# A change to a kernel

A Trainium2 kernel in Tile. Each change is traced through the code before it is run; then its result is given, and at the end why.

## The inputs

From the reference program:

~~~python
D_MODEL = 1024
BATCH = 1
SEQ = 128
DEPTH = 1
DEC_BATCH = 1
DEC_SEQ = 512
PAST_LEN = 128
GRID_W = 64
D_HYENA = 1024
N_HEADS = 16
HEAD_DIM = 64
D_ATTN = N_HEADS * HEAD_DIM
WIN_ROWS_MAX = 8
WIN_COLS = 16
FILTER_EMB = 33
FILTER_BANDS = (FILTER_EMB - 1) // 2
FILTER_HIDDEN = 64
DECAY_TARGET = 1e-2
FAST_DECAY_PCT = 0.3
SLOW_DECAY_PCT = 1.5
MIN_DECAY = math.log(DECAY_TARGET) / SLOW_DECAY_PCT
MAX_DECAY = math.log(DECAY_TARGET) / FAST_DECAY_PCT
DECAY_SHIFT = 0.05
LN_EPS = 1e-5
ALPHA = (2.0 * DEPTH) ** 0.25
BETA = (8.0 * DEPTH) ** -0.25
D_IN = 4 * D_HYENA + 4 * D_ATTN + 2 * D_MODEL
NEG_INF = -1e30
kernel_name = "hyena_natten_gated_deepnorm_step"
_drawn_inputs = setup_inputs
def setup_inputs(seed: int = 0) -> dict:
    key = jax.random.key(seed)
    ks = jax.random.split(key, 24)
    def nrm(k, shape, s):
        return jax.random.normal(k, shape, jnp.float32) * s
    return {
        "x_prompt": nrm(ks[0], (BATCH, SEQ, D_MODEL), 1.0),
        "x_sample": nrm(ks[1], (DEC_BATCH, DEC_SEQ, D_MODEL), 1.0),
        "c": nrm(ks[2], (DEC_BATCH, D_MODEL), 1.0),
        "cache_k": nrm(ks[3], (DEC_BATCH, DEPTH, PAST_LEN, N_HEADS, HEAD_DIM), 1.0),
        "cache_v": nrm(ks[4], (DEC_BATCH, DEPTH, PAST_LEN, N_HEADS, HEAD_DIM), 1.0),
        "c_ctx": nrm(ks[5], (D_MODEL,), 1.0),
        "w_ada": nrm(ks[6], (DEPTH, D_MODEL, 3 * D_MODEL), 0.5 * D_MODEL ** -0.5),
        "b_ada": nrm(ks[7], (DEPTH, 3 * D_MODEL), 0.02),
        "w_in": nrm(ks[8], (DEPTH, D_MODEL, D_IN), D_MODEL ** -0.5),
        "conv_w": nrm(ks[9], (DEPTH, 3, 3 * D_HYENA), 0.5),
        "conv_b": nrm(ks[10], (DEPTH, 3 * D_HYENA), 0.02),
        "filt_w1": nrm(ks[11], (DEPTH, FILTER_EMB, FILTER_HIDDEN), FILTER_EMB ** -0.5),
        "filt_b1": nrm(ks[12], (DEPTH, FILTER_HIDDEN), 0.1),
        "filt_w2": nrm(ks[13], (DEPTH, FILTER_HIDDEN, FILTER_HIDDEN), FILTER_HIDDEN ** -0.5),
        "filt_b2": nrm(ks[14], (DEPTH, FILTER_HIDDEN), 0.1),
        "filt_w3": nrm(ks[15], (DEPTH, FILTER_HIDDEN, 2 * D_HYENA), 0.1 * FILTER_HIDDEN ** -0.5),
        "filt_freq": 1.0 + nrm(ks[16], (DEPTH, 2, FILTER_HIDDEN), 0.1),
        "hyena_d": nrm(ks[17], (DEPTH, D_HYENA), 0.5),
        "rpb": nrm(ks[18], (DEPTH, N_HEADS, 2 * WIN_ROWS_MAX - 1, 2 * WIN_COLS - 1), 0.1),
        "w_bh": nrm(ks[19], (DEPTH, D_HYENA, D_MODEL), BETA * D_HYENA ** -0.5),
        "w_ba": nrm(ks[20], (DEPTH, D_ATTN, D_MODEL), BETA * D_ATTN ** -0.5),
        "w_out": nrm(ks[21], (DEPTH, D_MODEL, D_MODEL), BETA * D_MODEL ** -0.5),
        "ln_g": 1.0 + nrm(ks[22], (DEPTH, D_MODEL), 0.01),
        "ln_b": nrm(ks[23], (DEPTH, D_MODEL), 0.01),
    }
def setup_inputs(seed=0):
    import zlib
    import numpy as np
    out = dict(_drawn_inputs(seed))
    spreads = {}
    factors = {'c': 2.863,
     'cache_k': 8.0,
     'cache_v': 8.0,
     'conv_w': 3.017,
     'conv_b': 8.0,
     'filt_w1': 4.364,
     'filt_b1': 8.0,
     'filt_w2': 4.569,
     'filt_b2': 8.0,
     'filt_w3': 4.2,
     'filt_freq': 8.0,
     'hyena_d': 4.01,
     'rpb': 8.0,
     'w_bh': 3.058,
     'w_ba': 4.928,
     'w_out': 2.879,
     'ln_g': 5.65,
     'ln_b': 5.817}
    for name, (base, spread) in spreads.items():
        noise = np.random.default_rng([zlib.crc32(name.encode()), seed]).standard_normal(out[name].shape)
        drawn = base * np.exp(spread * noise) if base else spread * noise
        out[name] = __import__('jax').numpy.asarray(drawn.astype(out[name].dtype))
    for name, factor in factors.items():
        out[name] = (out[name] * factor).astype(out[name].dtype)
    return out
~~~

## The kernel

This version passes the check below. Parts that the changes do not touch are left out, as marked.

~~~python
import math
from contextlib import ExitStack
import numpy as np
import concourse.bass as bass
import concourse.tile as tile
from concourse import mybir
from concourse._compat import with_exitstack
F32 = mybir.dt.float32
F32R = mybir.dt.float32r
AF = mybir.ActivationFunctionType
ALU = mybir.AluOpType
PSUM = bass.MemoryType.PSUM
D = 1024
LP = 128
LS = 512
NK = 8
NT = 640
# ... lines 18 to 27 left out
T_Q, T_K, T_V, T_GA, T_MH, T_MA, T_BH, T_BA, T_WO = 32, 40, 48, 56, 64, 72, 80, 88, 96
# ... lines 29 to 37 left out
def tile_hyena_natten_step(ctx: ExitStack, tc: tile.TileContext, a, o):
    nc = tc.nc
    P = 128
    def f(ap):
        return ap.bitcast(F32)
# ... lines 43 to 46 left out
    pinned = [True]
    last = []
    def load_to(dst, src):
        ins = nc.sync.dma_start(dst, src)
        last[:] = [ins]
        if pinned[0]:
            tc.keep_in_program_order(ins)
    def weave(main, side, n_main, n_side):
        done, taken = 0, 0
        for _ in main:
            done += 1
            while taken * n_main < done * n_side:
                if next(side, StopIteration) is StopIteration:
                    break
                taken += 1
        for _ in side:
            pass
    def now(gen):
        while True:
            try:
                next(gen)
# ... lines 68 to 70 left out
    const = left.enter_context(tc.tile_pool(name="const", bufs=1))
    wp = left.enter_context(tc.tile_pool(name="wp", bufs=2))
    yhp = left.enter_context(tc.tile_pool(name="yhp", bufs=1))
    hp = right.enter_context(tc.tile_pool(name="hp", bufs=1, side="right"))
# ... lines 75 to 83 left out
    def row(pool, tag, name, dt=F32, bufs=NK + 1, n=NT):
        return pool.tile([P, NT + 4 if tag == "yh" else NT], dt, tag=tag, bufs=bufs, name=name)[:, :n]
    out = {"x0": {}}
    dram = ctx.enter_context(tc.tile_pool(name="dram", bufs=1, space=bass.MemoryType.DRAM))
    yh_d, ya_d, mh_d, ma_d, yu_d = (dram.tile([NK, P, NT], F32, tag=t, name=t) for t in ("yh_d", "ya_d", "mh_d", "ma_d", "yu_d"))
    v_d = dram.tile([4, P, 1280], F32, tag="v_d", name="v_d")
    tok_d = dram.tile([16, P, NT], F32, tag="tok_d", name="tok_d")
    def load_pack(i):
        pack = const.tile([P, sum(n for _, n in PACKS[i])], F32, tag=f"pack{i}", name=f"pack{i}")
        load_to(pack[:], a[f"pack{i}"])
# ... lines 94 to 99 left out
    bss = const.tile([P, 2, NK], F32, tag="bss", name="bss")
    class Rows:
        def __init__(self, tag, name):
            self.most = hp.tile([P, NK - 2, NT], F32R, tag=tag, name=name)
# ... lines 104 to 110 left out
    st = const.tile([P, NK, 32], F32, tag="st", name="st")
    early, raws, banks = {}, {}, {}
    def wraw(i):
        raws[i] = wp.tile([P, 1024], F32, tag="raw", name=f"raw{i}")
        load_to(raws[i][:], a["wall"][i])
    def wtile(i, eng=None, dst=None, width=P):
        if i in early:
            return early.pop(i)
        if i not in raws:
            wraw(i)
        if dst is None:
            wh = wp.tile([P, 1024], F32R, tag="wh", name=f"wh{i}")
            wl = wp.tile([P, 1024], F32R, tag="wl", bufs=3, name=f"wl{i}")
            dst = [wh[:]], [wl[:]]
        raw, n = raws.pop(i), 1024 // len(dst[0])
        if eng == "dma":
            (wh,), (wl,) = dst
            nc.scalar.activation(wl, raw[:], AF.Copy, scale=-1.0)
            nc.gpsimd.dma_start(wl, a["wall"][i], accum_op=ALU.add)
            nc.scalar.activation(wh, raw[:], AF.Copy)
        else:
            for j, (wh, wl) in enumerate(zip(*dst)):
                split(wh, wl, raw[:, n * j : n * j + n], eng)
        return [[w[c // n][:, c % n : c % n + width] for c in range(0, 1024, width)] for w in dst]
# ... lines 135 to 138 left out
    def bank(i, ps_pair=None):
        return ps_pair or [acc(f"mm{i}_{hf}") for hf in range(2)]
    def accumulate(ps, w, k, xh, xl, lead=(0, 1, 2)):
        passes = (w[0], xh), (w[0], xl), (w[1], xh)
        for i in lead:
            wt, x = passes[i]
            for hf in range(2):
                nc.tensor.matmul(
                    ps[hf][:, :HALF], wt[k], x[:, hf * HALF : (hf + 1) * HALF],
                    start=(i == 0 and k == 0), stop=(i == lead[2] and k == NK - 1), skip_group_check=True,
                )
    def proj(i, xh=None, xl=None, eng=None, dst=None):
        if i in banks:
            return banks.pop(i)
        w = wtile(i, eng, dst)
        ps = bank(i)
        for k in range(NK):
            accumulate(ps, w, k, xh[k] if xh else hH[:, k], xl[k] if xl else hL[:, k])
            if k < NK - 1:
# ... lines 158 to 165 left out
    def temp(tag, name, bufs=1):
# ... lines 167 to 192 left out
    def hidden_layers():
        hf1 = temp("u", "hf1", 4)[:64]
        yield from sin_layer(64, out["fs1"], out["fw1"][:33], out["zemb"], hf1)
        hf2 = temp("minus", "hf2")[:]
        yield from sin_layer(P, out["fs2"], out["fw2"][:64], hf1, hf2)
# ... lines 198 to 200 left out
    def ada(ch, ps, raw):
        load_to(raw, a["wada"][ch])
        for t in range(2):
            for j in range(4):
                kt = 4 * t + j
                nc.tensor.matmul(
                    ps[32 * j : 32 * j + 32, :], st[:, kt, :], raw[:, P * kt : P * kt + P],
                    start=(t == 0), stop=(t == 1), skip_group_check=True, tile_position=(0, 32 * j),
                )
    def prologue():
# ... lines 211 to 216 left out
        def work(items, ps):
            for item in items.split():
                if item[0] == "w":
                    for _ in range(int(item[1:])):
                        nc.tensor.matmul(ps[:, 256:], hid[:, :P], hid[:, :256], start=True, stop=True, skip_group_check=True)
                else:
                    i, j = int(item[0]), int(item[1])
                    accumulate(banks[i], early[i], j, hH[:, j], hL[:, j], lead=(0, 1, 2) if j < 1 else (0, 2, 1))
        def begin(i, dst=None, ps_pair=None):
            early[i] = wtile(i, dst=dst)
            banks[i] = bank(i, ps_pair)
        def step(n):
            for _ in range(n):
                next(filt, None)
        th0 = const.tile([P, 2 * NK], F32, tag="th0", name="th0")
# ... lines 232 to 238 left out
        nc.vector.tensor_copy(bss[:, 0], out["bss"][:, :NK])
        nc.vector.tensor_scalar_add(bss[:, 1], out["bss"][:, NK:], 1.0)
        for k in range(NK):
# ... lines 242 to 246 left out
            row_ = hwa.tile([P, 2 * P], F32, tag="fb", bufs=2, name=f"row{k}")
            nc.scalar.activation(row_[:], psa[:, : 2 * P], AF.Copy)
            step(layers[k][0])
            xt = row(yhp, "yh", f"xt{k}")
            load_to(xt[:], a["xT"][:, k])
            if k == 0:
                load_pack(1)
                out["zemb"] = temp("u", "zemb", 4)[:33]
                load_to(out["zemb"], a["zemb"])
# ... lines 256 to 281 left out
            elif k == 1:
                w1 = [row(yhp, "yh", f"w1_{i}", F32R)[:, :512] for i in range(4)]
                begin(1, (w1[:2], w1[2:]), (aux("mm1lo"), aux("mm1hi")))
            elif k == 7:
                w9 = hw.tile([P, 2, 1024], F32R, tag="X", name="w9")
                early[9] = wtile(9, dst=([w9[:, 0]], [w9[:, 1]]))
                load_filter(0)
                out["dft"] = hw.tile([P, 2560], F32, tag="F", name="draw")
                for i in range(2):
                    load_to(out["dft"][:, i * 1280 : i * 1280 + 1280], a["dft"][:, i * 1280 : i * 1280 + 1280])
# ... lines 292 to 298 left out
    def dft_consts():
        raw = out["dft"]
        for i in range(4):
            cs = slice(i * 640, i * 640 + 640)
            for ins in split(dftH[:].rearrange("p a b c d -> p (a b c d)")[:, cs], dftL[:].rearrange("p a b c d -> p (a b c d)")[:, cs], raw[:, cs]):
# ... lines 304 to 310 left out
    def load_decay(q, cls):
        pre[q, cls] = hwa.tile([P, 256], F32, tag="dec", bufs=2, name=f"dec{q}_{cls}")
        load_to(pre[q, cls][:], a["decay"][:, q, cls])
    def load_filter(q):
        pre[q] = hwa.tile([P, 512], F32, tag="sd", bufs=2, name=f"w3_{q}")
        load_to(pre[q][:], a["fw3"][:, q])
        load_decay(q, 0)
        load_decay(q, 2)
    def filter_spectrum(q):
# ... lines 320 to 336 left out
        def src(cls):
            ps = aux(f"fl{q}_{cls}")
# ... lines 339 to 344 left out
            sd = hwa.tile([P, 2, 256], F32, tag="fb", bufs=2, name=f"sd{q}_{cls}")
            nc.vector.tensor_tensor(sd[:], two(ps[:]), dec[:].unsqueeze(1).to_broadcast([P, 2, 256]), op=ALU.mult)
            sh = hw.tile([P, 2, 256], F32R, tag="shl", bufs=4, name=f"sh{q}_{cls}")
            sl = hw.tile([P, 2, 256], F32R, tag="shl", bufs=4, name=f"sl{q}_{cls}")
# ... lines 349 to 393 left out
    for i in range(2):
# ... lines 395 to 398 left out
        zss.append(zs)
# ... lines 400 to 408 left out
    def conv_tile(i, dst):
        lo, hi = yield from proj(i, eng="dma")
# ... lines 411 to 425 left out
    def gate_tile(i, dst, eng=None):
        ps = yield from proj(i, eng=eng)
# ... lines 428 to 430 left out
    def quarter_head(q):
        us = []
        out[f"u{q}"] = us
        for i in range(2):
# ... lines 435 to 437 left out
            yield from conv_tile(n, u)
            yield
            yield from conv_tile(8 + n, x1)
            nc.vector.tensor_tensor(u[:, :NG], u[:, :NG], x1[:, :NG], op=ALU.mult)
            us.append(u)
            yield
    half_done = set()
    def gate_conv(n):
        if n in half_done:
            y = row(yhp, "yh", f"yu{n}")
            product_in_blocks(y, out["x0"].pop(n), out[f"u{n // 2}"][n % 2])
            nc.gpsimd.dma_start(yu_d[n], y)
        half_done.add(n)
    def quarter_tail(q):
        for i in range(2):
            n = 2 * q + i
            out["x0"][n] = row(yhp, "yh", f"x0_{n}", n=NG + 1)
            yield from conv_tile(16 + n, out["x0"][n])
            gate_conv(n)
            yield
    def long_conv(q):
        us, F, ident = out[f"u{q}"], out[f"F{q}"], out["ident"]
        def src(cls):
            ps = aux(f"ut{q}_{cls}")
# ... lines 462 to 464 left out
            uh = hw.tile([P, 256], F32R, tag="uhl", bufs=4, name=f"uh{q}_{cls}")
            ul = hw.tile([P, 256], F32R, tag="uhl", bufs=4, name=f"ul{q}_{cls}")
# ... lines 467 to 509 left out
    def long_conv_back(q):
# ... lines 511 to 529 left out
        for g, rs_ in enumerate(((0, 2), (1, 3), (4,))):
            pb = aux(f"yb{q}_{g}")
            dst = ye[:, 2 * g : 2 * g + 2] if g < 2 else yp[:]
            for i, r in enumerate(rs_):
                s = pq[:, r : r + 6 : 5] if r < 4 else R[:, 4:10:5]
                ph = hw.tile([P, 2, 256], F32R, tag="shl", bufs=4, name=f"ph{q}_{r}")
                pl = hw.tile([P, 2, 256], F32R, tag="shl", bufs=4, name=f"pl{q}_{r}")
# ... lines 537 to 563 left out
    def values(m, home=None):
        w = [wtile(T_V + 2 * m + i, "dma", width=256) for i in range(2)]
        ps = [acc(f"v{m}_{i}") for i in range(2)]
        def passes(k):
            wh, wl = w[k // 4][0][k % 4], w[k // 4][1][k % 4]
            return ((hH, wh, k == 0, False), (hL, wh, False, False), (hH, wl, False, k == NK - 1))
# ... lines 570 to 587 left out
        if home is None:
            v = out[f"v{m}"] = slot(m, "v", f"v{m}")
            for c, p in ((0, parts[0]), (512, parts[1]), (1024, pe[:, :256])):
                nc.scalar.activation(v[:, c : c + p.shape[-1]], p, AF.Copy)
        else:
            for i, p in enumerate(parts):
                v = hwa.tile([P, NG + 1], F32, tag="cv", bufs=2, name=f"v{m}_{i}")
# ... lines 595 to 604 left out
    def reload_values(m):
        out[f"v{m}"] = slot(m, "v", f"v{m}")
        load_to(out[f"v{m}"][:], v_d[m])
    N_VALUES = 11
    N_CONV, N_BACK = 10, 9
    SUMS = ("t2", "t3", "t1", "t4")
    def token_sums(r):
# ... lines 612 to 616 left out
        a_, b_ = (two(row(yhp, "yh", f"ts{r}{i}")) for i in range(2))
        def keep(name, t):
            at_ = 4 * SUMS.index(name) + 2 * r
            hi, lo = (row(yhp, "yh", f"{name}{r}{i}", F32R) for i in range(2))
            split(two(hi), two(lo), t)
            for i, x in enumerate((hi, lo)):
                nc.gpsimd.dma_start(tok_d[at_ + i], f(x))
# ... lines 624 to 628 left out
        keep("t1", b_)
# ... lines 630 to 643 left out
    def braid(x, y):
        gens = [x, y]
        while gens:
            for g in list(gens):
                if next(g, StopIteration) is StopIteration:
# ... lines 649 to 651 left out
    def chain(*gens):
        for g in gens:
            yield from g
    with tc.manual_schedule(engines={mybir.EngineType.PE, mybir.EngineType.DVE, mybir.EngineType.Activation}):
        prologue()
    tc.keep_in_program_order(last[0])
    head = quarter_head(0)
    next(head)
    dft_consts()
    weave(head, filter_spectrum(0), 2 + NK, N_FILTER)
    pinned[0] = False
    sums = chain(token_sums(0), token_sums(1))
    def along(main, side, every):
        for i, _ in enumerate(main):
            if i % every == 0:
                next(side, None)
            yield
    for q in range(3):
        weave(along(chain(quarter_head(q + 1), quarter_tail(q), values((2, 3, 1)[q], v_d)), sums, 6),
              chain(long_conv(q), braid(long_conv_back(q), filter_spectrum(q + 1))), 6 * NK + N_VALUES, N_CONV + N_BACK + N_FILTER)
    ident = out["ident"]
    def rows(h):
        return slice(64 * h, 64 * h + 64)
    def blk(b, n):
        return slice(LP + 64 * b, LP + 64 * (b + n))
    PS_ = slice(PC, PC + LP)
    SLOT = dict(q=NT, ql=NT, k=896, kl=896, v=5 * 256)
    def slot(j, tag, name, dt=F32):
        pool = out["slots_l" if j % 2 == 0 else "slots_q" if tag[0] == "q" else "slots_r"]
        return pool.tile([P, SLOT[tag]], dt, tag=tag, name=name)
    def whole(t):
        return t
    def heads_of(t):
        return two(t)[:, :, :P]
    def at_once(fn):
        fn()
    def q_half(j, hf, src, then=at_once):
        if f"q{j}" not in out:
            out[f"q{j}"], out[f"ql{j}"] = [slot(j, t, f"{t}{j}", F32R) for t in ("q", "ql")]
        q, ql = out[f"q{j}"], out[f"ql{j}"]
        parts = (
            ((slice(256, 576), slice(0, HALF)),) if hf else
            ((slice(0, 128), slice(0, 128)), (slice(128, 256), slice(192, 320)), (slice(576, NT), B7))
        )
        for cs, ss in parts:
            nc.scalar.activation(q[:, cs], src[:, ss], AF.Copy, scale=0.125)
        def lows():
            for cs, ss in parts:
                nc.vector.scalar_tensor_tensor(ql[:, cs], src[:, ss], 0.125, f(q[:, cs]), op0=ALU.mult, op1=ALU.subtract)
        then(lows)
    def queries(j):
        for hf, p in enumerate((yield from proj(T_Q + j, eng="dma"))):
            q_half(j, hf, p[:, :HALF])
        yield
    def cached_keys(j):
        raw = out[f"ck{j}"] = const.tile([P, 196], F32, tag="pack1", name=f"ck{j}")[:, :P]
        load_to(raw, a["ck"][j])
    def k_half(j, hf, src, sign=1.0, then=at_once):
        if f"k{j}" not in out:
            out[f"k{j}"], out[f"kl{j}"] = [slot(j, t, f"{t}{j}", F32R) for t in ("k", "kl")]
        k, kl = out[f"k{j}"], out[f"kl{j}"]
        parts = (
            ((slice(128, 192), whole, src[:, :64]), (slice(320, 832), heads_of, two(src[:, 64:HALF]))) if hf else
            ((slice(704, 768), whole, src[:, B7]), (slice(0, 128), whole, src[:, B01]), (KP, whole, src[:, PS_]))
        )
        for cs, shape, x in parts:
            nc.scalar.activation(shape(k[:, cs]), x, AF.Copy, scale=sign)
        if not hf:
            kp = const.tile([P, P], F32, tag="kp", name=f"kp{j}")[:]
            nc.scalar.activation(kp, src[:, PS_], AF.Copy, scale=sign)
            nc.sync.dma_start(o["new_kT"][j], kp)
            raw = out[f"ck{j}"]
            nc.scalar.activation(heads_of(k[:, 192:704]), raw.unsqueeze(1).to_broadcast([P, 2, P]), AF.Copy)
        def lows():
            for cs, shape, x in parts:
                nc.vector.scalar_tensor_tensor(shape(kl[:, cs]), x, sign, f(shape(k[:, cs])), op0=ALU.mult, op1=ALU.subtract)
            if not hf:
                for cs in (slice(192, 320), slice(448, 576)):
                    nc.vector.tensor_tensor(kl[:, cs], raw, f(k[:, cs]), op=ALU.subtract)
        then(lows)
    def keys(j):
        cached_keys(j)
        for hf, p in enumerate((yield from proj(T_K + j, eng="dma"))):
            k_half(j, hf, p[:, :HALF])
        yield
# ... lines 737 to 779 stand in the diff
                edges[b, h] = at.tile([P, 384], F32, tag=f"edge{b}{h}", name=f"edge{b}{h}")
                nc.gpsimd.memset(edges[b, h][:, c : c + 64], 0.0)
        yield
    at = sp = tp = None
    queue, time = [], [0]
    spare = []
    def scratch():
        for t in (hH, hL):
            for k in range(2):
                load_to(f(t[:, k, HALF:]), f(t[:, 2 + k, :HALF]))
        for tag in ("hHp", "hLp"):
            t = hp.tile([P, 2, NT], F32, tag=tag, name=f"spare_{tag}")
            spare.extend(t[:, k, c] for k in range(2) for c in CS)
    def later(fn, n=1):
        queue.append((time[0] + n, fn))
    def tick():
        time[0] += 1
        due = [fn for t, fn in queue if t <= time[0]]
        queue[:] = [x for x in queue if x[0] > time[0]]
        for fn in due:
            fn()
    def drain():
        while queue:
            tick()
    tok = {t: [[], []] for t in SUMS}
    def bias_tile(hd):
        tm = at.tile([P, 1024], F32, tag="tm", bufs=4, name=f"tm{hd}")
        load_to(tm[:], a["bias"][hd])
        return tm
    def score(dst, j, qs, ks):
        q, ql, k, kl = (out[f"{t}{j}"] for t in ("q", "ql", "k", "kl"))
        for i, (x, y) in enumerate(((q, k), (ql, k), (q, kl))):
            for h in range(2):
                nc.tensor.matmul(dst[h], x[rows(h), qs], y[rows(h), ks], start=i == 0, stop=i == 2, skip_group_check=True)
    def scores(j, b, s):
        lo, hi = KWIN[b]
        score([t[:, : hi - lo] for t in s], j, blk(2 * b, 2), slice(lo, hi))
    LIVE = (slice(64, 384), slice(0, 384), slice(0, 384), slice(0, 320))
    def probs(ns, ss):
        sm = at.tile([P, 3, 6], F32, tag="sm", bufs=3, name=f"sm{ns[0]}")
        todo = []
        for i, n in enumerate(ns):
            j, b = divmod(n, 4)
            lo, hi = TWIN[b]
            ps = [
                edges[b, h] if b in (0, 3) else at.tile([P, 384], F32, tag="p", bufs=4, name=f"p{j}_{h}_{b}") for h in range(2)
            ]
            head[j][b] = ps
            todo += [(ps[h][:, LIVE[b]], ss[n][h][:, : hi - lo], head[j]["tm"][h][:, lo:hi], 2 * i + h) for h in range(2)]
        j, b = divmod(ns[0], 4)
        pp = at.tile([P, 2, P], F32, tag="pp", bufs=2, name=f"pp{j}") if b == 0 else None
        head[j].setdefault("pp", pp)
        def reduced(part):
            def run():
                for pv, s_, t_, c in part:
                    nc.vector.tensor_tensor_reduce(
                        pv, s_, t_, -1.0, 3.0e38, ALU.add, ALU.min, accum_out=sm[:, 0, c : c + 1]
                    )
            return run
        def powers(part):
            def run():
                for pv, _, _, c in part:
                    nc.scalar.activation(
                        pv, pv, AF.Exp, scale=-1.0, bias=sm[:, 0, c : c + 1], accum_out=sm[:, 1, c : c + 1]
                    )
            return run
        def prompt(stage):
            def run():
                for h in range(2):
                    s_, c = ss[ns[0]][h][:, 384:512], 4 + h
                    if stage == 0:
                        nc.vector.tensor_reduce(sm[:, 0, c : c + 1], s_, axis=mybir.AxisListType.X, op=ALU.max, negate=True)
                    else:
                        nc.scalar.activation(
                            pp[:, h], s_, AF.Exp, scale=1.0, bias=sm[:, 0, c : c + 1], accum_out=sm[:, 1, c : c + 1]
                        )
            return run
        def scaled():
            n = 6 if b == 0 else 4
            nc.vector.reciprocal(sm[:, 2, :n], sm[:, 1, :n])
            for pv, _, _, c in todo:
# ... lines 861 to 877 left out
    def transposed(j, b, ps, pp, delay):
# ... lines 879 to 881 left out
        for h in range(2):
            pt = aux(f"pt{j}_{h}_{b}")
            for i, (_, c) in enumerate(CHUNKS[b]):
# ... lines 885 to 887 left out
            ptS = at.tile([P, 512], F32, tag="pts", bufs=4, name=f"pts{j}_{h}_{b}")
            copied(ptS, pt, 384 if pp is None else 512)
            res.append(ptS)
        return res
    def pvm(dst, lhs, rhs, start, stop):
        nc.tensor.matmul(dst, lhs, rhs, start=start, stop=stop, skip_group_check=True)
    head = {}
    def block_scores(n, s):
        j, b = divmod(n, 4)
        if b == 0:
            cv = at.tile([P, P], F32, tag="cacheV", bufs=2, name=f"cv{j}")
            load_to(cv[:], a["cv"][:, j * P : j * P + P])
            head[j] = dict(cv=cv, tm=biases.pop(j))
            score([t[:, 384:512] for t in s], j, slice(0, LP), KP)
        scores(j, b, s)
    def val(j, t, h):
        c = 256 * t + P * (j % 2) + 64 * h
        return out[f"v{j // 2}"][:, c : c + 64]
    def gated(j, o_, *spans):
        def run():
            yo = tp.tile([P, P], F32, tag="yo", bufs=3, name=f"yo{j}")
            c0 = 0
            for cols in spans:
                n = cols.stop - cols.start
                nc.vector.tensor_tensor(yo[:, c0 : c0 + n], out[f"sg{j}"][:, cols], o_[:, c0 : c0 + n], op=ALU.mult)
                (nc.scalar if j == 7 else nc.sync).dma_start(ya_d[j][:, cols], yo[:, c0 : c0 + n])
                c0 += n
        later(run, 3)
    def block_values(n, o_):
        j, b = divmod(n, 4)
        for i, (t, _) in enumerate(CHUNKS[b]):
            for h in range(2):
                lhs = head[j]["cv"][:, rows(h)] if t is None else val(j, t, h)
                pvm(o_[rows(h)], lhs, head[j]["t", b][h][:, i * P : i * P + P], i == 0, i == 2)
        gated(j, o_, *((slice(192 + P * b, 320 + P * b),) if b < 3 else (slice(576, NT), B7)))
    def prompt_values(j, o_):
        for h in range(2):
            pvm(o_[rows(h)], val(j, 0, h), head[j]["t", 2][h][:, 384:], True, True)
        gated(j, o_, PS_)
    def tiled(i):
        ns = [n for n in (2 * i, 2 * i + 1) if n < 4 * NK]
        ss = {n: [aux(f"s{n}_{h}") for h in range(2)] for n in ns} or {0: [aux(f"ov{i}_{h}") for h in range(2)]}
        spare = [t[:, 384:] for n, pair in ss.items() if n % 4 or not ns for t in pair]
        for n in ns:
            block_scores(n, ss[n])
        for n in (2 * i - 4, 2 * i - 3):
            if n >= 0:
                block_values(n, spare.pop(0))
        j, b = divmod(2 * i - 4, 4)
        if b == 2 and j >= 0:
            if not spare:
                spare.append(aux(f"op{j}")[:, 384:])
            prompt_values(j, spare.pop(0))
            del head[j]
        if ns:
            probs(ns, ss)
            if ns[0] % 4 == 0 and ns[0] // 4 + 1 < NK:
                biases[ns[0] // 4 + 1] = [bias_tile(2 * (ns[0] // 4) + 2 + h) for h in range(2)]
    def turned(i):
        for n in (2 * i - 2, 2 * i - 1):
            j, b = divmod(n, 4)
            st_ = head[j]
            st_["t", b] = transposed(j, b, st_[b], st_["pp"] if b == 2 else None, 1 + n % 2)
    def attend(j):
        for i in range(2 * j, 2 * j + 2 if j < 7 else 2 * j + 4):
            tiled(i)
            yield
            if 0 < i < 17:
                turned(i)
                yield
    N_ATT = 4
    def gate_a(j):
        out[f"sg{j}"] = sg = at.tile([P, NT], F32, tag="sg", bufs=2, name=f"sg{j}")
        yield from gate_tile(T_GA + j, sg[:], "dma")
        yield
    def operand(name):
        if name in tok:
            return lambda i, k: tok[name][i][k // 2][:, HALF * (k % 2) : HALF * (k % 2) + HALF]
        i0, j = int(name[1]) - 1, int(name[2]) - 1
        if name == "b11":
            return lambda i, k: (hH, hL)[i][:, k % 2, CS[k // 2]]
        return lambda i, k: (hH, hL)[i][:, 4 * i0 + k, CS[j]]
    ORDER = ("b11", "t2", "t3", "t1", "b21", "t4", "b22")
    RING = ("wl", "wl", "wh", "wl", "wh")
# ... lines 972 to 986 stand in the diff
        nc.gpsimd.dma_start(s2, wall[i1][:, :512], accum_op=ALU.add)
        nc.gpsimd.dma_start(s3, wall[i1][:, 512:], accum_op=ALU.add)
        sums_[p] = [a11, None, s2, s3, a12, a22, None]
    def sum1(p):
        s_ = sums_[p]
        s_[1] = s_[6] = sp.tile([P, 512], F32, tag="s", bufs=3, name=f"s1_{p}")[:]
        nc.vector.tensor_tensor(s_[1], s_[2], s_[5], op=ALU.add)
    def sum6(p):
        s_ = sums_[p]
        nc.vector.tensor_tensor(s_[6], s_[4], s_[6], op=ALU.add)
    def high(g):
        if g < 7 * len(pairs):
            tag = RING[g % 5]
            made[g] = wp.tile([P, 2, 512], F32R, tag=tag, bufs=2 if tag == "wh" else 3, name=f"wb{g}")
            nc.scalar.activation(made[g][:, 0], sums_[g // 7][g % 7], AF.Copy)
    def low(g):
        if g < 7 * len(pairs):
            nc.vector.tensor_tensor(made[g][:, 1], sums_[g // 7][g % 7], f(made[g][:, 0]), op=ALU.subtract)
    def ring(name, *ids):
        n = rings[name] = rings.get(name, -1) + 1
        return spare[ids[n % len(ids)]]
    def new_c():
        return ring("c", 1, 2, 3, 4)
    def pair_tile(p, use):
        ps = {}
        def post(j, dst):
            if j == 0:
                ps["u"] = ring("u", 0)
                nc.scalar.activation(ps["u"], dst, AF.Copy)
            elif j == 1:
                nc.vector.tensor_tensor(ps["u"], ps["u"], dst, op=ALU.subtract)
            elif j == 4:
                use(0, 0, dst)
            else:
                c = ps["c"] = ps["c"] if j == 3 else new_c()
                nc.vector.tensor_tensor(c, dst, c if j == 3 else ps["u"], op=ALU.add)
                if j != 2:
                    later(lambda: use(*{3: (1, 1), 5: (1, 0), 6: (0, 1)}[j], c))
        for j in range(7):
            g = 7 * p + j
            if j < 4:
                ps["xyvz"[j]] = acc(f"sp{p}_{j}")[:, :HALF]
            dst, x = ps["xyvzxvz"[j]], operand(ORDER[j])
            for k in range(4):
                wh, wl = (made[g][:, i, P * k : P * k + P] for i in range(2))
                for i, (wk, xi) in enumerate(((wh, 0), (wh, 1), (wl, 0))):
                    nc.tensor.matmul(
                        dst, wk, x(xi, k), start=j < 4 and k == 0 and i == 0, stop=k == 3 and i == 2, skip_group_check=True,
                    )
                if k == 1:
                    tick()
                    t = g + AHEAD + 1
                    if t < 7 * len(pairs) and t % 7 in (1, 6):
                        (sum1 if t % 7 == 1 else sum6)(t // 7)
                    for t in (g + AHEAD - 1, g + AHEAD) if g == 0 else (g + AHEAD,):
                        high(t)
                        if t < AHEAD:
                            low(t)
                    yield
            tick()
            low(g + AHEAD)
            later(lambda j=j, dst=dst: post(j, dst))
            if j == 3:
                load_pair(p + 2)
            yield
    def queries_keys(p, j):
        cached_keys(j)
        return pair_tile(p, lambda i, hf, src: k_half(j, hf, src, -1.0, later) if i else q_half(j, hf, src, later))
    def gates_a(p, j):
        def use(i, hf, src):
            if f"sg{j + i}" not in out:
                out[f"sg{j + i}"] = at.tile([P, NT], F32, tag="sg", bufs=2, name=f"sg{j + i}")
            sg = out[f"sg{j + i}"][:, CS[hf]]
            nc.scalar.activation(sg, src, AF.Tanh, scale=0.5)
            later(lambda: gate(sg, src, SIGN[i]))
        return pair_tile(p, use)
    def mix(p, m):
        dst, n0 = mh_d if m < 4 else ma_d, 2 * (m % 4)
        def use(i, hf, src):
            th = new_c() if hf == i == 0 else src
            nc.scalar.activation(th, src, AF.Tanh, scale=0.5 * SIGN[i])
            nc.scalar.dma_start(dst[n0 + i][:, CS[hf]], th)
        return pair_tile(p, use)
    def gates_h(p, m):
        yu = {}
        def fetch(i, hf):
            yu[i, hf] = ring("yu", 6, 7, 8)
            load_to(yu[i, hf], yu_d[2 * m + i][:, CS[hf]])
        def use(i, hf, src):
            th, y = spare[5], new_c() if hf == i == 0 else src
            nc.scalar.activation(th, src, AF.Tanh, scale=0.5)
            def rest():
                nc.vector.scalar_tensor_tensor(y, th, SIGN[i], src, op0=ALU.add, op1=ALU.mult)
                nc.vector.tensor_tensor(y, y, yu[i, hf], op=ALU.mult)
                nc.gpsimd.dma_start(yh_d[2 * m + i][:, CS[hf]], y)
                if (i, hf) == (1, 1):
                    fetch(0, 1)
            later(rest)
        for i, hf in ((1, 1), (0, 0), (1, 0)):
            fetch(i, hf)
        return pair_tile(p, use)
    N_PAIR = 14
    HEADS = ("h0 m0", "q2 h1 m1", "q3 m2 a2", "q4 h2 m3", "q5 m4 a4", "q6 h3 m5", "q7 a6", "m6 m7")
    MAKE = dict(a=gates_a, h=gates_h, q=queries_keys, m=mix)
    def tiles_of(item):
        n = int(item[1:])
        return {
            "a": (T_GA + n, T_GA + n + 1), "h": (24 + 2 * n, 25 + 2 * n), "q": (T_Q + n, T_K + n),
            "m": ((T_MH if n < 4 else T_MA) + 2 * (n % 4), (T_MH if n < 4 else T_MA) + 2 * (n % 4) + 1),
        }[item[0]]
# ... lines 1097 to 1102 stand in the diff
        return row(yhp, "yh", f"yhs{i}", F32R)[:] if i < 13 else row(tp, "tr", f"yhs{i}", F32R, 4)[:]
    yhH, yhL, yraw = [], [], {}
    def yh_raw(n):
        if n not in (4, 5):
            if n % 2 == 0:
                out["stage"] = slot(0, "v", f"yhraw{n}")
            yraw[n] = out["stage"][:, NT * (n % 2) : NT * (n % 2) + NT]
        else:
            yraw[n] = slot(1, ("q", "ql")[n % 2], f"yhraw{n}")[:]
        load_to(yraw[n], yh_d[n])
    def yh_split(n):
        yhH.append(yh_home(2 * n))
# ... lines 1115 to 1127 stand in the diff
            for _ in mains(j):
                done += 1
                while taken * n_main < done * n_side:
                    if next(side, StopIteration) is StopIteration:
                        break
                    taken += 1
            for _ in side:
                drain()
        drain()
    ac.close()
    pinned[0] = True
    for n in range(2):
        yh_raw(n)
        yh_split(n)
    wraw(T_BH)
    yh_raw(2)
    yh_raw(3)
    wraw(T_BH + 1)
    for n in range(4, 6):
        yh_raw(n)
    for n in range(2, NK):
        yh_split(n)
        if n in (3, 4):
            yh_raw(n + 3)
    mp = tail.enter_context(tc.tile_pool(name="mp", bufs=1, side="right"))
    lp = left.enter_context(tc.tile_pool(name="lp", bufs=1))
    yaHs, yaLs = (Rows(t, f"ya_{t}") for t in ("hH", "hL"))
    yaH, yaL = ([t[:, n] for n in range(NK)] for t in (yaHs, yaLs))
    gbc = lp.tile([P, 2, D], F32, tag="gbc", name="gbc")
    def gate_rows():
        for k in range(NK):
            raw = slot(k % 2, "v", f"gate{k}")[:, :D]
            load_to(raw, a["wgate"][k])
            yield
            for c in range(2):
                s_ = st[:, k, c : c + 1]
                if k == 0:
                    ins = nc.vector.tensor_scalar_mul(gbc[:, c], raw, s_)
                else:
                    ins = nc.vector.scalar_tensor_tensor(gbc[:, c], raw, s_, gbc[:, c], op0=ALU.mult, op1=ALU.add)
                if c == 0:
                    tc.keep_in_program_order(ins)
    wo = {}
    def wo_row(t, i, n):
        return lp.tile([P, D], F32R, tag=f"{t}{i}", name=f"{t}{i}_{n}")[:]
    def out_weight(k):
        raw = wp.tile([P, D], F32, tag="raw", name=f"wo{k}")
        load_to(raw[:], a["wall"][T_WO + k])
        if k < 4:
            wh, wl = (wo_row(t, k, T_WO + k) for t in ("woh", "wol"))
        else:
            if k < 6:
                wh = slot(k - 4, "v", f"woh{k}", F32R)[:, :D]
            else:
                wh = wp.tile([P, D], F32R, tag="wh", name=f"woh{k}")[:]
            if k == 5:
                wl = wp.tile([P, D], F32R, tag="raw", name="wol5")[:]
            else:
                wl = wp.tile([P, D], F32R, tag="wl", bufs=3, name=f"wol{k}")[:]
        wo[k] = wh, wl
        split(wh, wl, raw[:])
    def mixed(src, n, tag, bufs):
        th = row(mp, tag, f"{tag}{n}", bufs=bufs)
        load_to(th[:], src[n])
        return th
    side = gate_rows()
    mhs = []
    for n in range(NK):
        ps = now(proj(T_BH + n, yhH, yhL, dst=[[wo_row(t, 0, T_BH + n)] for t in ("woh", "wol")] if n == 2 else None))
        wraw(T_BH + n + 2)
        th = mixed(mh_d, n, "mh", NK)
        mhs.append(th)
        for p, cs in zip(ps, CS):
            gate(th[:, cs], p)
        raw = slot(1, ("q", "ql")[n % 2], f"yaraw{n}")
        load_to(raw[:], ya_d[n])
        split(yaH[n], yaL[n], raw[:])
        next(side, None)
    mH, mL = yhH, yhL
    eps = lp.tile([P, 1], F32, tag="eps", name="eps")
    nc.gpsimd.memset(eps[:], LN_EPS)
    def gate_bias():
        quarter = lp.tile([P, 1], F32R, tag="quarter", name="quarter")
        nc.scalar.activation(quarter[:], eps[:], AF.Copy, scale=0.0, bias=0.25)
        b0 = wp.tile([P, D], F32, tag="raw", name="b0")
        load_to(b0[:], a["rows"][0:1].to_broadcast([P, D]))
# ... lines 1214 to 1216 left out
                gt = out["slots_r"].tile([P, 2, 384], F32R, tag="kl" if (c0 // 384 + c) % 2 else "k", name="gt")
# ... lines 1218 to 1223 left out
    for n in range(NK):
        ps = now(proj(T_BA + n, yaH, yaL))
        if n < NK - 2:
# ... lines 1227 to 1232 left out
        next(side, None)
# ... lines 1234 to 1242 left out
    def out_tile(t, split_cols):
        c0 = PC if t == 0 else SC + (t - 1) * P
        if split_cols:
            po = [aux(f"out{t}_{i}") for i in range(len(split_cols))]
            parts = [[(po[i][:, : n], c, n)] for i, (c, n) in enumerate(split_cols)]
        else:
            parts = [[(acc(f"out{t}_{hf}")[:], hf * 512, 512) for hf in range(2)]]
# ... lines 1250 to 1261 left out
    def norm_tile(t, ps, last):
        x = fin.tile([P, D], F32, tag="x", bufs=2, name=f"x{t}")
        load_to(x[:], a["xB"][t])
# ... lines 1265 to 1293 left out
    for i in range(2):
        load_to(bc[:, i], a["rows"][i + 1 : i + 2].to_broadcast([P, D]))
# ... lines 1296 to 1298 left out
def _host_constants():
    f32 = np.float32
    zs, decs = [], []
    for L in (LS, LP):
# ... lines 1303 to 1312 left out
        else:
            zs.append(z)
            decs.append(dec)
# ... lines 1316 to 1342 left out
def _layout(inp):
# ... lines 1344 to 1350 left out
    wall = np.concatenate(
# ... lines 1352 to 1377 left out
    out = dict(
# ... lines 1379 to 1382 left out
        wall=wall, convw=convw, hyd=g["hyena_d"][0].reshape(8, 128).T,
# ... lines 1384 to 1388 left out
def _packed(arrays):
    for i, parts in enumerate(PACKS):
        pack, c0 = np.zeros((128, sum(n for _, n in parts)), np.float32), 0
        for name, n in parts:
            v = arrays.pop(name)
# ... lines 1394 to 1398 left out
def kernel(**inputs):
    import concourse.bacc as _bacc
    from concourse.bass_utils import run_bass_kernel_spmd as _run
# ... lines 1402 to 1414 left out
~~~

## The check

Each version is built for the chip and then run in the instruction-level simulator with its race detector on. The run must end, and the outputs must be finite and agree with the reference within bounds. A version can fail by a data race, a semaphore race, a deadlock, NaN or inf, wrong values, a read of memory that it has not written, or a refusal by the build. The simulator fills memory that was never written with NaN and refuses most reads of bytes that still belong to an earlier tile. Tile gives a tile its slot at its first write; tiles of one tag take their slots in the order in which the code first writes them, while other ready work may be reordered; a deadlock over slots is found when the kernel is built.

## Change 1, to the kernel above

~~~diff
--- before.py
+++ after.py
@@ -737,43 +737,43 @@
     def hand_over():
         yield from quarter_tail(3)
         hwa_stack.close()
+        load_sums(0, SUMS[:3])
         out["slots_l"] = left.enter_context(tc.tile_pool(name="slots_l", bufs=1))
         out["slots_q"] = left.enter_context(tc.tile_pool(name="slots_q", bufs=1))
         yield from chain(values(0), queries(0), keys(0))
         out["slots_r"] = left.enter_context(tc.tile_pool(name="slots_r", bufs=1))
-        yield from chain(queries(1), keys(1))
-        reload_values(1)
+        yield from queries(1)
         wraw(T_GA)
         wraw(T_GA + 1)
-        load_pair(0)
+        yield from keys(1)
+        early[T_GA] = wtile(T_GA, "dma")
+    def first_gates():
+        early[T_GA + 1] = wtile(T_GA + 1)
         yield from gate_a(0)
-        load_pair(1)
         for g in range(AHEAD - 1):
             if g == 1:
                 sum1(0)
             high(g)
             low(g)
         yield from gate_a(1)
-        scratch()
     tail = ctx.enter_context(ExitStack())
     ac = ctx.enter_context(ExitStack())
     edges, biases = {}, {}
+    homes = []
+    def load_sums(r, names):
+        for name in names:
+            for i in range(2):
+                pool, tag, bufs = homes.pop(0) if r else (yhp, "yh", NK + 1)
+                t = row(pool, tag, f"{name}_{r}{i}", F32R, bufs)
+                tok[name][i].append(t)
+                load_to(f(t), tok_d[4 * SUMS.index(name) + 2 * r + i])
     def attention_setup():
         nonlocal at, sp, tp
         hy.close()
         sp = ac.enter_context(tc.tile_pool(name="sp", bufs=1, side="right"))
         tp = left.enter_context(tc.tile_pool(name="tp", bufs=1))
-        homes = iter([(tp, "tr", 4)] * 4 + [(sp, "tr", 3)] * 3 + [(yhp, "yh", NK + 1)])
+        homes[:] = [(sp, "tr", 3)] * 3 + [(tp, "tr", 4)] * 4 + [(yhp, "yh", NK + 1)]
         at = ac.enter_context(tc.tile_pool(name="at", bufs=1, side="right"))
-        for name in SUMS:
-            if name == "t1":
-                biases[0] = [bias_tile(h) for h in range(2)]
-            for r in range(2):
-                for i in range(2):
-                    pool, tag, bufs = (yhp, "yh", NK + 1) if r == 0 else next(homes)
-                    t = row(pool, tag, f"{name}_{r}{i}", F32R, bufs)
-                    tok[name][i].append(t)
-                    load_to(f(t), tok_d[4 * SUMS.index(name) + 2 * r + i])
         spare.append(sp.tile([P, HALF], F32, tag="yu", name="yu")[:])
         for b, c in ((0, 0), (3, 320)):
             for h in range(2):
@@ -972,15 +972,19 @@
     SIGN = (1.0, -1.0)
     AHEAD = 4
     made, sums_, rings = {}, {}, {}
+    def load_a(p):
+        raws["a", p] = wp.tile([P, 1024], F32, tag="raw", name=f"ra{p}")
+        load_to(raws["a", p][:], a["wall"][pairs[p][0]])
     def load_pair(p):
-        if p >= len(pairs):
-            return
+        if p < len(pairs):
+            load_a(p)
+            load_b(p)
+    def load_b(p):
         i0, i1 = pairs[p]
         wall = a["wall"]
-        ra = wp.tile([P, 1024], F32, tag="raw", name=f"ra{p}")
+        ra = raws.pop(("a", p))
         rb = sp.tile([P, 1024], F32, tag="rb", bufs=2, name=f"rb{p}")
         s2 = sp.tile([P, 512], F32, tag="s", bufs=3, name=f"s2_{p}")[:]
-        load_to(ra[:], wall[i0])
         load_to(rb[:], wall[i1])
         load_to(s2, wall[i0][:, :512])
         a11, a12, s3, a22 = (r[:, 512 * h : 512 * h + 512] for r in (ra, rb) for h in range(2))
@@ -1097,6 +1101,15 @@
     items = [item for h in HEADS for item in h.split()]
     pairs = [tiles_of(item) for item in items]
     weave(hand_over(), chain(long_conv(3), long_conv_back(3), attention_setup()), 4 * NK + N_VALUES, N_CONV + N_BACK + 1)
+    raws["a", 0] = slot(1, "v", "ra0")
+    load_to(raws["a", 0][:, :1024], a["wall"][pairs[0][0]])
+    load_b(0)
+    load_sums(1, SUMS[:2])
+    biases[0] = [bias_tile(h) for h in range(2)]
+    load_sums(1, SUMS[2:3])
+    load_sums(0, SUMS[3:])
+    load_sums(1, SUMS[3:])
+    load_pair(1)
     def yh_home(i):
         if i < 4:
             return slot(0, ("q", "ql", "k", "kl")[i], f"yhs{i}", F32R)[:, :NT]
@@ -1115,13 +1128,16 @@
         yhL.append(yh_home(2 * n + 1))
         split(yhH[n], yhL[n], yraw[n])
     def mains(j):
-        if j in (3, 5):
+        if j in (1, 3, 5):
             reload_values((j + 1) // 2)
         p = sum(len(h.split()) for h in HEADS[:j])
         for item in HEADS[j].split():
             yield from MAKE[item[0]](p, int(item[1:]))
             p += 1
     with tc.manual_schedule(engines={mybir.EngineType.PE, mybir.EngineType.DVE, mybir.EngineType.Activation}):
+        for _ in first_gates():
+            pass
+        scratch()
         for j in range(8):
             side, n_main, n_side = attend(j), N_PAIR * len(HEADS[j].split()), N_ATT if j < 7 else N_ATT + 3
             done = taken = 0
~~~

### Trace

1. The hunks, in order.
- `hand_over`: gains `load_sums(0, SUMS[:3])` (six "yh" tiles), loses `reload_values(1)` and both `load_pair` calls; `wraw(T_GA)`, `wraw(T_GA + 1)` move before `keys(1)`; `early[T_GA]` is built ("raw", "wh", "wl").
- `first_gates`: new generator holding `early[T_GA + 1]`, both `gate_a`, the first `high`/`low`.
- `load_sums`, `homes`: token sums load in pieces; `homes` now puts `sp` "tr" before `tp` "tr".
- `load_pair` splits into `load_a` ("raw") and `load_b` ("rb", "s").
- After the weave: `ra0` goes to `slot(1, "v")`; `load_b(0)`, remaining sums, `biases[0]`, `load_pair(1)`.
- `mains`: `reload_values(1)` at j = 1.
- `first_gates()` and `scratch()` move inside `manual_schedule`.

2. Do names resolve while tracing? `tok` is assigned before the weave runs `hand_over`, and `load_sums` is defined before that too. `homes[:]` is filled by `attention_setup`, which the weave runs to its end, before the first `load_sums(1, ...)`. Pops: t2 takes 2, t3 2, t1 2, t4 2, total 8 of 3 + 4 + 1 = 8. For t4, r = 0 is appended before r = 1, so `tok[name][i][k // 2]` indexes correctly; for t2, t3, t1 r = 0 comes from `hand_over`. `tok_d` is written by `sums`, which advances in the q loop, before either version's loads. `at` was needed by `gate_a`; it now runs after the weave, where `at` exists. No tracing error here.

3. The "raw" tag: pool `wp`, `bufs=2`, so two slots. Code order of first writes in the new `hand_over`, after `queries(1)`:
- `wraw(T_GA)`: raw56, written by `load_to`.
- `wraw(T_GA + 1)`: raw57, written by `load_to`.
- `keys(1)` calls `cached_keys(1)` then `proj(T_K + 1, eng="dma")`. Tile 41 is not in `banks`, and `wtile` has `if i not in raws: wraw(i)`. No printed line prefetches 41; lines 158 to 165 of `proj` are left out. So raw41 is the third "raw" tile.
In the old order raw41 came before raw56 and raw57.

4. Who frees raw56 so that raw41 gets a slot? Its readers are in `early[T_GA] = wtile(T_GA, "dma")`: `nc.scalar.activation(wl, raw[:], AF.Copy, scale=-1.0)` and `nc.scalar.activation(wh, raw[:], AF.Copy)`. These stand after `keys(1)` in the code. The stretch is outside `manual_schedule`, so Tile may hoist ready work past the ScalarE reads of raw41. The question is whether these two are ready.

5. Their outputs are new tiles `wh56` (tag "wh", 2 slots) and `wl56` (tag "wl", 3 slots). Tiles of one tag are first written in code order. `wtile(41)` inside `keys(1)` creates `wh41` and `wl41` earlier in the code, and writes them by the same two activations reading raw41. So:
- first write of `wl56` and `wh56` comes after first write of `wl41` and `wh41`;
- those read raw41, which needs a "raw" slot;
- raw41 is first written after raw56 and raw57, which hold both slots;
- raw56 is released only after `wl56` and `wh56` are written.
That is a cycle, regardless of free "wh"/"wl" slots.

6. Can raw57 be released instead? Its reader is `wtile(T_GA + 1)` in `first_gates`, which writes `wh57` and `wl57` through `split`. These are later still in the "wh"/"wl" order, behind `wh41`, `wl41`, and inside `manual_schedule`. The second slot stays held as well. Could the loads of 56 and 57 be delayed behind raw41? The same-tag rule forbids it: the code writes raw56, raw57, raw41 in that order.

7. Is there a route by which 41 is already loaded? `raws[41]` or `early[41]` would need a look-ahead in the left-out tail of `proj`. The printed code prefetches only explicitly (`wraw(T_BH)`, `wraw(T_BH + n + 2)`, `wraw(T_GA)`). An automatic `wraw(i + 1)` in `proj` would not reach 41 from `queries(1)` (tile 33); from `keys(0)` (tile 40) it would hold raw41 across raw33, then raw56, raw57, and raw41 would be consumed ahead in order. Nothing printed shows such a look-ahead, and the explicit `wraw(T_BH + 1)` before `proj(T_BH)` fits its absence. On the printed lines the cycle of step 5 holds.

8. The "yh" tag, 9 slots. Six sum tiles are now taken right after `quarter_tail(3)`, while `long_conv(3)` and `long_conv_back(3)` run. `gate_conv` holds `x0_6`, `x0_7` until the second half is done, then asks for `yu6`, `yu7`. Count: 2 + 6 = 8, `yu6` is the ninth; `product_in_blocks` then frees `x0_6` for `yu7`. This fits if nothing else in "yh" is live; the body of `long_conv_back` is mostly left out. Later t4 r = 0 takes two and the last home one: 6 + 2 + 1 = 9, as before. The count is tight but closes.

9. `ra0` in `slot(1, "v")`: pool `slots_r`, shape [128, 1280], written on `[:, :1024]`. `load_b` reads `a11`, `a12` as columns 0:512 and 512:1024, both written. The slot is then wanted by `reload_values(1)` at j = 1, after pair 0 ("h0") used `a11` (g = 0, in `first_gates`) and `a12` (g = 4, and `sum6`, in head 0). First use of `v1`: `val(j, ...)` with j // 2 = 1, j = 2, block n = 8, reached when 2i − 4 = 8, i = 6, in `attend(3)`. `attend(1)` covers i = 2, 3, blocks 0 to 3, using `v0`. The reload precedes its readers by two heads.

10. `load_pair(1)` puts `ra1` in "raw" after raw56, raw57, raw41; it would get a slot once raw56 and raw41 free. `load_pair(2)` at p = 0, j = 3 takes the other slot after raw57. "rb" holds rb0, rb1; "s" holds s2_0, s2_1, then s1_0: three of three. These counts would work absent step 5.

11. `scratch()` after `first_gates()`: it overwrites `hH`/`hL` rows 0, 1 after `gate_a(1)` as before, and Tile tracks the write after those matmul reads. The `homes` swap puts t2 and t3's first r = 1 tile in `sp` and the rest in `tp`, whose "tr" slots are reused by `yh_home` only after the attention loop. Unchanged sizes, no new space.

12. Weighing. Steps 3 to 6 give a cycle over the two "raw" slots with the first-write order of "wh"/"wl", certain on every schedule given the printed lines, and met when the kernel is scheduled, before any simulation. The "yh" count is a lesser, possible risk of the same kind. The only escape is an unprinted prefetch of tile 41. The forecast is a deadlock found at build.

Verdict before the run: it deadlocks (chance of passing: 14 in 100).

### Result

The version deadlocked.

~~~text
DeadlockException: Deadlock detected!
Tile spare_hLp_4485 (needed by I-4487, InstDMACopy from kernel.py::50) is waiting for a slot of tag 'hLp' of pool 'hp' (bufs=1); all of that tag's slots are held by hLp_88.
Tile v2_6088 (needed by I-6089, InstDMACopy from kernel.py::50) is waiting for a slot of tag 'v' of pool 'slots_l' (bufs=1); all of that tag's slots are held by v0_3903.
Tile raw41_4233 (needed by I-4234, InstDMACopy from kernel.py::50) is waiting for a slot of tag 'raw' of pool 'wp' (bufs=2); all of that tag's slots are held by raw56_4227, raw57_4229.
Tile rb2_4615 (needed by I-4617, InstDMACopy from kernel.py::50) is waiting for a slot of tag 'rb' of pool 'sp' (bufs=2); all of that tag's slots are held by rb0_4315, rb1_4347.
Tile v1_4873 (needed by I-4874, InstDMACopy from kernel.py::50) is waiting for a slot of tag 'v' of pool 'slots_r' (bufs=1); all of that tag's slots are held by ra0_4313.
Tile tm4_4927 (needed by I-4928, InstDMACopy from kernel.py::50) is waiting for a slot of tag 'tm' of pool 'at' (bufs=4); all of that tag's slots are held by tm0_4329, tm1_4331, tm2_4529, tm3_4531.
Tile ck3_5487 (needed by I-5488, InstDMACopy from kernel.py::50) is waiting for a slot of tag 'pack1' of pool 'const' (bufs=1); all of that tag's slots are held by ck2_4875.
Tile cv2_5503 (needed by I-5504, InstDMACopy from kernel.py::50) is waiting for a slot of tag 'cacheV' of pool 'at' (bufs=2); all of that tag's slots are held by cv0_4505, cv1_4891.
If the tiles on a line above must be live at the same time, raise bufs= for their tag or give some of them another tag.
  line 1422, in kernel: with tile.TileContext(nc, schedule_with_timeline_sim=True) as tc:
~~~

## Trying a fix

Steps 3 to 6 found it: raw41_4233 waits while raw56_4227 and raw57_4229 hold both "raw" slots of `wp`. The repair writes raw41 first, by `wraw(T_K + 1)`, and keeps both gate loads ahead of `keys(1)`.

~~~diff
--- before.py
+++ after.py
@@ -744,4 +744,5 @@
         out["slots_r"] = left.enter_context(tc.tile_pool(name="slots_r", bufs=1))
         yield from queries(1)
+        wraw(T_K + 1)
         wraw(T_GA)
         wraw(T_GA + 1)
~~~

The "raw" order becomes 41, 56, 57, ra1, which is also the order of their reads. `wtile` finds raw41 in `raws` and frees it for raw57; `early[T_GA]` frees raw56 for ra1. The ring's "wl" and "wh" tiles then fit after `gate_a(0)`. The message lists no "yh" or "tr" wait, so step 8's count seems to hold. What remains is a fault later in the attention loop that the first one hid, or a race; passing is likelier. Chance of passing: 83 in 100.

The patched version passed the check.

The run confirms that the patched version builds and passes in the simulator; it was not run on a chip. The patch cures the fault for the check: `raw41` is written first. "keeps both gate loads ahead of `keys(1)`" holds for the code order only. With two slots, `raw57` waits until the activations in `keys(1)` have read `raw41`, so that part of its early load is given up. No other printed place needs the same mend.

## Why change 1 failed

The deciding rule is the check's description of Tile, not a skill page: tiles of one tag are first written in code order. It binds the "raw" loads and the "wh" and "wl" writes alike, so hoisting ready work cannot break the cycle.

In the kernel before the change, both `wraw` calls stood after `keys(1)`. That order protected these lines: `raw41` was first written before either gate tile, so the two gate tiles could not hold both slots while it waited. The patch restores that order of the "raw" tiles and keeps the rest of the change.

On a chip. The build stops while the instructions are being ordered, so no program exists and nothing reaches a chip.

The trace in hindsight. Step 5 decided it, with step 6 closing the second slot. The result settles step 7's doubt: `raw41` is numbered after both gate tiles, so no left-out line prefetched it.

Step 9 holds: block 8, at i = 6 in `attend(3)`, is the first that can read `v1`, and the reload stands two heads before it. Step 11 is false in "the rest in `tp`": `tp` takes four of the remaining five tiles, and the last entry of `homes` is a "yh" tile, as step 8 counts. The verdict does not rest on it.

The second risk, the "yh" count of step 8, rested on left-out lines. The message lists no "yh" wait, and the patched version keeps those loads and passes. Steps 2 and 3 also leaned on left-out lines.

To carry over. When a prefetch is moved ahead of a call that allocates from the same tag, count the tiles of that tag held at once against `bufs`. Then check whether the readers that free them depend on the blocked load, either directly or, as here, because they write tags whose earlier tiles depend on it.
